# A change to a kernel

A Trainium2 kernel in Tile for eight cores. Each change is traced through the code before it is run; then its result is given, and at the end why.

## The inputs

From the reference program:

~~~python
D_MODEL = 1024
BATCH = 1
SEQ = 512
DEPTH = 1
DEC_BATCH = 1
DEC_SEQ = 256
PAST_LEN = 128
HEAD_DIM = 64
N_HEADS_A = 8
N_HEADS_B = 8
N_KV_B = 2
WIDTH_A = N_HEADS_A * HEAD_DIM
WIDTH_B = N_HEADS_B * HEAD_DIM
KV_WIDTH_B = N_KV_B * HEAD_DIM
MIX_WIDTH = WIDTH_A + WIDTH_B
DILATED_PATTERNS = ((128, 1), (512, 4), (2048, 16))
GRID_W = 64
ROPE_THETA = 10000.0
Q_BLOCK = 128
LN_EPS = 1e-5
RMS_EPS = 1e-6
NEG_BIG = -1e30
DEEPNORM_ALPHA = (2.0 * DEPTH) ** 0.25
DEEPNORM_BETA = (8.0 * DEPTH) ** -0.25
IN_SIZES = (WIDTH_A, WIDTH_A, WIDTH_A, WIDTH_A, WIDTH_B, KV_WIDTH_B, KV_WIDTH_B, WIDTH_B)
IN_WIDTH = 4 * WIDTH_A + 2 * WIDTH_B + 2 * KV_WIDTH_B
IN_SPLITS = tuple(int(v) for v in np.cumsum(IN_SIZES)[:-1])
kernel_name = "hymba_dilated_gqa_axial_encoder"
_drawn_inputs = setup_float32
def setup_float32(seed: int = 0) -> dict:
    key = jax.random.key(0)
    ks = jax.random.split(key, 8)
    x_prompt = jax.random.normal(ks[0], (BATCH, SEQ, D_MODEL), jnp.float32)
    x_sample = jax.random.normal(ks[1], (DEC_BATCH, DEC_SEQ, D_MODEL), jnp.float32)
    col_scale = np.concatenate([
        np.ones(WIDTH_A), np.ones(WIDTH_A), np.full(WIDTH_A, DEEPNORM_BETA), np.ones(WIDTH_A),
        np.ones(WIDTH_B), np.ones(KV_WIDTH_B), np.full(KV_WIDTH_B, DEEPNORM_BETA), np.ones(WIDTH_B),
    ]).astype(np.float32)
    w_in = jax.random.normal(ks[2], (DEPTH, D_MODEL, IN_WIDTH), jnp.float32) * (D_MODEL ** -0.5)
    w_in = w_in * jnp.asarray(col_scale)[None, None, :]
    w_out = jax.random.normal(ks[3], (DEPTH, MIX_WIDTH, D_MODEL), jnp.float32) * (MIX_WIDTH ** -0.5) * DEEPNORM_BETA
    q_norm = 1.0 + 0.02 * jax.random.normal(ks[4], (DEPTH, HEAD_DIM), jnp.float32)
    k_norm = 1.0 + 0.02 * jax.random.normal(ks[5], (DEPTH, HEAD_DIM), jnp.float32)
    ln_g = 1.0 + 0.02 * jax.random.normal(ks[6], (DEPTH, D_MODEL), jnp.float32)
    ln_b = 0.02 * jax.random.normal(ks[7], (DEPTH, D_MODEL), jnp.float32)
    return {"x_prompt": x_prompt, "x_sample": x_sample, "w_in": w_in, "w_out": w_out,
            "q_norm": q_norm, "k_norm": k_norm, "ln_g": ln_g, "ln_b": ln_b}
def setup_float32(seed=0):
    import zlib
    import numpy as np
    out = dict(_drawn_inputs(seed))
    spreads = {}
    factors = {'q_norm': 27.684, 'k_norm': 22.899, 'ln_g': 7.48, 'ln_b': 7.843}
    for name, (base, spread) in spreads.items():
        noise = np.random.default_rng([zlib.crc32(name.encode()), seed]).standard_normal(out[name].shape)
        drawn = base * np.exp(spread * noise) if base else spread * noise
        out[name] = __import__('jax').numpy.asarray(drawn.astype(out[name].dtype))
    for name, factor in factors.items():
        out[name] = (out[name] * factor).astype(out[name].dtype)
    return out
def setup_inputs():
    return {k: jnp.asarray(v).astype(jnp.bfloat16) for k, v in setup_float32(0).items()}
~~~

## The kernel

This version passes the check below.

~~~python
import numpy as np
import concourse.bass as bass
from concourse import mybir
AF = mybir.ActivationFunctionType
ALU = mybir.AluOpType
AX = mybir.AxisListType
BF = mybir.dt.bfloat16
F16 = mybir.dt.float16
F32 = mybir.dt.float32
ALPHA = 2.0 ** 0.25
LN_EPS = 1e-5
RMS_EPS = 1e-6
NEG_BIG = -1e30
def input_shard_spec():
    return {}
def _rope_base():
    out = np.zeros((128, 2, 2, 2, 2, 32), np.float32)
    pos = np.arange(512)
    inv64 = (1.0 / (10000.0 ** (np.arange(0, 64, 2, dtype=np.float32) / 64))).astype(np.float32)
    inv32 = (1.0 / (10000.0 ** (np.arange(0, 32, 2, dtype=np.float32) / 32))).astype(np.float32)
    ang_a = pos.astype(np.float32)[:, None] * inv64[None, :]
    row, col = (pos // 64).astype(np.float32), (pos % 64).astype(np.float32)
    ang_b = np.concatenate([row[:, None] * inv32[None, :], col[:, None] * inv32[None, :]], axis=1)
    s = 8.0 ** -0.5
    for i, ang in enumerate((ang_a, ang_b)):
        for c, fn in enumerate((np.cos, np.sin)):
            out[:, :, i, c] = (fn(ang.astype(np.float64)) * s).reshape(2, 2, 128, 32).transpose(2, 0, 1, 3)
    return out
def _mask_strip():
    p = np.arange(128)[:, None]
    u = np.arange(896)[None, :]
    d = u - 384 - p
    c = (abs(d) <= 64) * 1 + ((d % 4 == 0) & (abs(d) <= 256)) + ((d % 16 == 0) & (abs(d) <= 1024))
    return np.where(c > 0, np.log(np.maximum(c, 1)), NEG_BIG).astype(np.float32)
def kernel(tc, ins, outs):
    nc = tc.nc
    xp, xs = ins["x_prompt"][0], ins["x_sample"][0]
    w_in, w_out = ins["w_in"][0], ins["w_out"][0]
    base_np = _rope_base()
    base_d = [nc.inline_tensor(np.ascontiguousarray(base_np[:, i]), name=f"rope_base{i}") for i in range(2)]
    strip_d = nc.inline_tensor(_mask_strip(), name="mask_strip")
    comb = (np.arange(128)[:, None] % 32 == np.arange(128)[None, :] % 32) / 1024.0
    consts = np.concatenate([np.eye(128), comb], axis=1).astype(np.float32)
    consts_d = nc.inline_tensor(consts, name="eye_comb")
    pid = nc.sync.partition_id()
    ctxs = []
    def pool(cm):
        ctxs.append(cm)
        return cm.__enter__()
    cst = pool(tc.sbuf_pool(name="cst", bufs=1))
    wk = pool(tc.sbuf_pool(name="wk", bufs=3))
    ps = pool(tc.psum_pool(name="ps", bufs=1))
    xT = [cst.tile([128, 8, 256], BF, name=f"xT{i}") for i in range(3)]
    w1 = cst.tile([128, 8, 4, 64], BF, name="w1")
    w2 = cst.tile([128, 8, 4, 64], BF, name="w2")
    base = [cst.tile([128, 2, 2, 2, 32], F32, name=f"base{i}") for i in range(2)]
    strip = cst.tile([128, 896], F32, name="strip")
    ec = cst.tile([128, 256], F32, name="ec")
    wo = cst.tile([128, 8, 1024], BF, name="wo")
    gqk = cst.tile([128, 2, 64], BF, name="gqk")
    gln = cst.tile([128, 2, 256], BF, name="gln")
    xres = cst.tile([96, 1024], BF, name="xres")
    eyef, combs = ec[:, 0:128], ec[:, 128:256]
    wr = w_in.rearrange("(k p) e -> p k e", p=128)
    kvh = pid // 4
    def load_w(dst, col):
        nc.sync.dma_start(out=dst, in_=wr[:, :, bass.ds(col, 64)])
    nc.sync.dma_start_transpose(xT[0][:], xs)
    nc.gpsimd.dma_start(out=gqk[:, 0, :], in_=ins["q_norm"][:, :].to_broadcast([128, 64]))
    nc.gpsimd.dma_start(out=gqk[:, 1, :], in_=ins["k_norm"][:, :].to_broadcast([128, 64]))
    nc.sync.dma_start(out=base[0][:], in_=base_d[0][:])
    load_w(w1[:, :, 2, :], pid * 64 + 2048)
    load_w(w1[:, :, 3, :], kvh * 64 + 2560)
    load_w(w1[:, :, 0, :], pid * 64)
    load_w(w1[:, :, 1, :], pid * 64 + 512)
    nc.sync.dma_start(out=ec[:], in_=consts_d[:])
    nc.sync.dma_start_transpose(xT[1][:], xp[0:256, :])
    nc.sync.dma_start(out=strip[:], in_=strip_d[:])
    nc.sync.dma_start(out=base[1][:], in_=base_d[1][:])
    nc.sync.dma_start_transpose(xT[2][:], xp[256:512, :])
    load_w(w2[:, :, 0, :], pid * 64 + 1024)
    load_w(w2[:, :, 1, :], kvh * 64 + 2688)
    load_w(w2[:, :, 2, :], pid * 64 + 1536)
    load_w(w2[:, :, 3, :], pid * 64 + 2816)
    for h in range(2):
        nc.sync.dma_start(
            out=wo[h * 64:(h + 1) * 64, :, :],
            in_=w_out[h * 512:(h + 1) * 512, :].rearrange("(r p) e -> p r e", p=64),
        )
    nc.sync.dma_start(out=xres[0:32, :], in_=xs[bass.ds(pid * 32, 32), :])
    for c in range(2):
        nc.sync.dma_start(out=xres[32 + 32 * c:64 + 32 * c, :], in_=xp[256 * c:256 * c + 256, :][bass.ds(pid * 32, 32), :])
    for i, nm in enumerate(("ln_g", "ln_b")):
        nc.sync.dma_start(
            out=gln[:, i, :],
            in_=ins[nm][:, :].rearrange("o (j c) -> (o j) c", j=4).unsqueeze(1).to_broadcast([4, 32, 256]))
    wz = cst.tile([128, 512], BF, name="wz")
    nc.vector.memset(wz[:], 0.0)
    warm = ps.tile([128, 512], F32, name="warm", tag="s", bufs=4)
    for i in range(12):
        nc.tensor.matmul(warm[:], lhsT=wz[:, 0:128], rhs=wz[:], start=True, stop=True)
    eye16 = cst.tile([128, 128], F16, name="eye16")
    eyeb = cst.tile([128, 128], BF, name="eyeb")
    ta = [cst.tile([128, 2, 2, 2, 64], F32, name=f"ta{i}") for i in range(2)]
    tb = [cst.tile([128, 2, 2, 2, 64], F32, name=f"tb{i}") for i in range(2)]
    gp = cst.tile([128, 2, 2, 64], F32, name="gp")
    mhalf = cst.tile([128, 4], F32, name="mhalf")
    nc.gpsimd.memset(mhalf[:], -0.5)
    for s in range(2):
        for h in range(2):
            nc.gpsimd.tensor_scalar(
                out=gp[:, s, h, :].rearrange("p (f a i) -> p f a i", f=2, a=2),
                in0=gqk[:, h, :].rearrange("p (a f i) -> p f a i", f=2, a=2),
                scalar1=1.0 - 2.0 * s, scalar2=None, op0=ALU.mult)
    def tables(i):
        for cs in range(2):
            for f in range(2):
                neg = cs == 1 and f == 1
                nc.gpsimd.tensor_scalar(
                    out=ta[i][:, cs, :, :, f * 32:f * 32 + 32],
                    in0=base[i][:, 0, cs].unsqueeze(2).to_broadcast([128, 2, 2, 32]),
                    scalar1=-1.0 if neg else 1.0, scalar2=None, op0=ALU.mult)
                nc.gpsimd.tensor_tensor(
                    out=tb[i][:, cs, :, :, f * 32:f * 32 + 32],
                    in0=base[i][:, 1, cs].unsqueeze(2).to_broadcast([128, 2, 2, 32]),
                    in1=gp[:, int(neg), :, f * 32:f * 32 + 32].unsqueeze(1).to_broadcast([128, 2, 2, 32]),
                    op=ALU.mult)
    tables(0)
    nc.gpsimd.tensor_copy(eye16[:], eyef)
    nc.gpsimd.tensor_copy(eyeb[:], eyef)
    tables(1)
    ncombs = cst.tile([128, 128], F32, name="ncombs")
    nc.gpsimd.tensor_scalar(out=ncombs[:], in0=combs, scalar1=-1.0, scalar2=None, op0=ALU.mult)
    epsc = cst.tile([128, 2], F32, name="epsc")
    nc.gpsimd.memset(epsc[:, 0:1], 0.0)
    nc.gpsimd.memset(epsc[:, 1:2], LN_EPS / ALPHA ** 2 * 256.0)
    qkT = cst.tile([128, 6, 2, 128], F16, name="qkT")
    V = cst.tile([128, 6, 128], BF, name="V")
    G = cst.tile([128, 6, 128], F32, name="G")
    mixT = [cst.tile([128, 8, 32], BF, name=f"mixT{i}") for i in range(3)]
    mixR = [cst.tile([128, 8, 32], BF, name=f"mixR{i}") for i in range(3)]
    yall = [cst.tile([128, 8, 256], BF, name=f"yall{i}") for i in range(3)]
    def proj(pr, wt):
        pj = ps.tile([128, 2, 2, 128], F32, name="pj", tag="pj", bufs=2)
        for b in range(2):
            for k in range(8):
                nc.tensor.matmul(pj[:, :, b, :], lhsT=xT[pr][:, k, b * 128:b * 128 + 128],
                                 rhs=wt[:, k].rearrange("p s c -> p (s c)"), start=(k == 0), stop=(k == 7))
        return pj
    def post_qk(pr, pj):
        ti = 0 if pr == 0 else pr - 1
        pa = pj[:, 0].rearrange("p b (h c) -> p (b h) c", h=2)
        pb = pj[:, 1].rearrange("p b (h c) -> p (b h) c", h=2)
        sq = wk.tile([128, 4, 64], F32, name="sq", bufs=2)
        nc.scalar.activation(out=sq[:], in_=pb, func=AF.Square)
        ss = wk.tile([128, 4], F32, name="ss")
        nc.vector.tensor_reduce(out=ss[:], in_=sq[:], axis=AX.X, op=ALU.add)
        ms = wk.tile([128, 4], F32, name="ms")
        nc.gpsimd.tensor_scalar(out=ms[:], in0=ss[:], scalar1=1.0 / 64, scalar2=RMS_EPS, op0=ALU.mult, op1=ALU.add)
        rr = wk.tile([128, 4], F32, name="rr")
        nc.gpsimd.tensor_tensor(out=rr[:], in0=ms[:], in1=mhalf[:], op=ALU.pow)
        t = wk.tile([128, 2, 4, 2, 64], F16, name="t", bufs=2)
        tabA = ta[ti][:].rearrange("p s b h c -> p s (b h) c")
        tabB = tb[ti][:].rearrange("p s b h c -> p s (b h) c")
        def sin_part(o, x, tab):
            nc.vector.tensor_tensor(
                out=o.rearrange("p h (f c) -> p h f c", f=2)[:, :, ::-1, :],
                in0=x.rearrange("p h (f c) -> p h f c", f=2),
                in1=tab.rearrange("p h (f c) -> p h f c", f=2), op=ALU.mult)
        nc.vector.tensor_tensor(out=t[:, 0, :, 0, :], in0=pa, in1=tabA[:, 0], op=ALU.mult)
        sin_part(t[:, 1, :, 0, :], pa, tabA[:, 1])
        xb = wk.tile([128, 4, 64], F32, name="xb", bufs=2)
        for h in range(4):
            nc.scalar.activation(
                out=xb[:, h, :].rearrange("p (f a i) -> p f a i", f=2, a=2),
                in_=pb[:, h, :].rearrange("p (a f i) -> p f a i", f=2, a=2),
                func=AF.Copy, scale=rr[:, h:h + 1])
        nc.vector.tensor_tensor(out=t[:, 0, :, 1, :], in0=xb[:], in1=tabB[:, 0], op=ALU.mult)
        sin_part(t[:, 1, :, 1, :], xb[:], tabB[:, 1])
        tp = ps.tile([128, 4, 128], F32, name="tp", tag="s", bufs=4)
        for h in range(4):
            for cs in range(2):
                nc.tensor.matmul(tp[:, h, :], lhsT=t[:, cs, h].rearrange("p h c -> p (h c)"), rhs=eye16[:],
                                 start=(cs == 0), stop=(cs == 1))
        nc.scalar.copy(qkT[:, 2 * pr:2 * pr + 2].rearrange("p b h c -> p (b h) c"), tp[:])
    def post_vg(pr, pj):
        sl = slice(2 * pr, 2 * pr + 2)
        nc.scalar.activation(out=V[:, sl, :], in_=pj[:, 0], func=AF.Copy, scale=0.5 / ALPHA)
        th = wk.tile([128, 2, 128], F32, name="th", bufs=2)
        nc.scalar.activation(out=th[:], in_=pj[:, 1], func=AF.Tanh, scale=0.5)
        nc.vector.scalar_tensor_tensor(out=G[:, sl, :], in0=th[:], scalar=1.0, in1=pj[:, 1], op0=ALU.add, op1=ALU.mult)
    def softmax(b, b0, nb):
        n = nb * 128
        i = b - b0
        sA = ps.tile([128, 512], F32, name="sA", tag="s", bufs=4)
        sB = ps.tile([128, 512], F32, name="sB", tag="s", bufs=4)
        for s, r in ((sA, slice(0, 64)), (sB, slice(64, 128))):
            nc.tensor.matmul(s[:, :n].rearrange("p (b c) -> p b c", b=nb), lhsT=qkT[r, b, 0, :], rhs=qkT[r, b0:b0 + nb, 1, :],
                             start=True, stop=True)
        nm = wk.tile([128, 2], F32, name="nm")
        den = wk.tile([128, 2], F32, name="den")
        sm = wk.tile([128, 512], F32, name="sm")
        o0 = 384 - 128 * i
        nc.vector.tensor_tensor_reduce(
            out=sm[:, :n], in0=sA[:, :n], in1=strip[:, o0:o0 + n], scale=-1.0, scalar=3.0e38,
            op0=ALU.add, op1=ALU.min, accum_out=nm[:, 0:1])
        nc.vector.tensor_reduce(out=nm[:, 1:2], in_=sB[:, :n], axis=AX.X, op=ALU.max, negate=True)
        P = wk.tile([128, 2, 512], BF, name="P")
        nc.scalar.activation(out=P[:, 0, :n], in_=sm[:, :n], func=AF.Exp, scale=-1.0, bias=nm[:, 0:1], accum_out=den[:, 0:1])
        nc.scalar.activation(out=P[:, 1, :n], in_=sB[:, :n], func=AF.Exp, bias=nm[:, 1:2], accum_out=den[:, 1:2])
        rden = wk.tile([128, 2], F32, name="rden")
        nc.vector.reciprocal(rden[:], den[:])
        return P, rden
    def values(b, b0, nb, P, rden):
        tp = ps.tile([128, 2, nb, 128], BF, name="ptp", tag="pt", bufs=1)
        pt = wk.tile([128, 2, nb, 128], BF, name="pt")
        for h in range(2):
            for c in range(nb):
                nc.tensor.transpose(tp[:, h, c, :], P[:, h, c * 128:c * 128 + 128], eyeb[:])
        nc.vector.tensor_copy(pt[:], tp[:])
        O = ps.tile([128, 128], F32, name="O", tag="o", bufs=1)
        for h in range(2):
            for c in range(nb):
                nc.tensor.matmul(O[:, h * 64:h * 64 + 64], lhsT=pt[:, h, c, :], rhs=V[:, b0 + c, h * 64:h * 64 + 64],
                                 start=(c == 0), stop=(c == nb - 1))
        on = wk.tile([128, 128], F32, name="on")
        for h in range(2):
            sl = slice(h * 64, h * 64 + 64)
            nc.scalar.activation(out=on[:, sl], in_=O[:, sl], func=AF.Copy, scale=rden[:, h:h + 1])
        mix = wk.tile([128, 128], BF, name="mix")
        nc.gpsimd.tensor_tensor(out=mix[:], in0=on[:], in1=G[:, b, :], op=ALU.mult)
        mt = ps.tile([128, 128], BF, name="mt", tag="pj", bufs=2)
        nc.tensor.transpose(mt[:], mix[:], eyeb[:])
        nc.scalar.copy(mixT[b // 2][:, (b % 2) * 4:(b % 2) * 4 + 4, :].rearrange("p s c -> p (s c)"), mt[:])
    def finish(pc):
        f = ps.tile([128, 256], F32, name="f", tag="pj", bufs=2)
        for R in range(-1, 8):
            for j in range(4):
                lh = eyeb[0:96, 32 * pc:32 * pc + 32] if R < 0 else mixR[pc][:, R, :]
                rh = xres[:, 256 * j:256 * j + 256] if R < 0 else wo[:, R, 256 * j:256 * j + 256]
                nc.tensor.matmul(f[32 * j:32 * j + 32, :], lhsT=lh, rhs=rh,
                                 start=(R == -1), stop=(R == 7), skip_group_check=True)
        ms = wk.tile([128, 2], F32, name="fms")
        junk = wk.tile([128, 256], F32, name="junk")
        nc.vector.tensor_reduce(out=ms[:, 0:1], in_=f[:], axis=AX.X, op=ALU.add)
        nc.scalar.activation(out=junk[:], in_=f[:], func=AF.Square, accum_out=ms[:, 1:2])
        tot = ps.tile([128, 3], F32, name="tot", tag="o", bufs=1)
        nc.tensor.matmul(tot[:, 0:2], lhsT=combs, rhs=epsc[:], start=True, stop=False)
        nc.tensor.matmul(tot[:, 0:2], lhsT=combs, rhs=ms[:], start=False, stop=True)
        nc.tensor.matmul(tot[:, 2:3], lhsT=ncombs[:], rhs=ms[:, 0:1], start=True, stop=True)
        mv = wk.tile([128, 3], F32, name="mv")
        nc.vector.tensor_copy(mv[:], tot[:])
        nv = wk.tile([128, 1], F32, name="nv")
        nc.vector.scalar_tensor_tensor(out=nv[:], in0=mv[:, 0:1], scalar=mv[:, 2:3], in1=mv[:, 1:2], op0=ALU.mult, op1=ALU.add)
        rs = wk.tile([128, 1], F32, name="rs")
        nc.gpsimd.tensor_tensor(out=rs[:], in0=nv[:], in1=mhalf[:, 0:1], op=ALU.pow)
        y0 = wk.tile([128, 256], F32, name="y0")
        nc.vector.scalar_tensor_tensor(out=y0[:], in0=f[:], scalar=mv[:, 0:1], in1=gln[:, 0, :], op0=ALU.subtract, op1=ALU.mult)
        y = wk.tile([128, 256], BF, name="y")
        nc.vector.scalar_tensor_tensor(out=y[:], in0=y0[:], scalar=rs[:], in1=gln[:, 1, :], op0=ALU.mult, op1=ALU.add)
        return y
    def store(pc):
        dst = outs[1][0] if pc == 0 else outs[0][0][256 * (pc - 1):256 * pc, :]
        for j in range(4):
            nc.sync.dma_start(out=dst[:, 256 * j:256 * j + 256].rearrange("(r t) c -> t r c", r=8),
                              in_=yall[pc][32 * j:32 * j + 32, :, :])
    with tc.collective(replica_groups=[list(range(8))], shared_outs=[m[:] for m in mixR] + [m[:] for m in yall], sems=6) as cc:
        def a2a(pc):
            inc = cc.remote_dma_broadcast_einops(mixR[pc][:], mixT[pc][:], remote_sem=cc.sems[pc], rearrange="R P S F -> S P R F")
            cc.wait_inc(cc.sems[pc], inc, acquire=[mixR[pc][:]])
        def gather(pc, y):
            inc = cc.remote_dma_broadcast_einops(yall[pc][:], y[:], remote_sem=cc.sems[3 + pc], repeat="R P F -> S P R F")
            cc.wait_inc(cc.sems[3 + pc], inc, acquire=[yall[pc][:]])
            store(pc)
        S, P = (0, 2), (2, 4)
        post_qk(0, proj(0, w1))
        s0 = softmax(0, *S)
        post_qk(1, proj(1, w1))
        s1 = softmax(1, *S)
        post_qk(2, proj(2, w1))
        post_vg(0, proj(0, w2))
        s2 = softmax(2, *P)
        values(0, *S, *s0)
        post_vg(1, proj(1, w2))
        values(1, *S, *s1)
        a2a(0)
        post_vg(2, proj(2, w2))
        s3 = softmax(3, *P)
        values(2, *P, *s2)
        s4 = softmax(4, *P)
        values(3, *P, *s3)
        a2a(1)
        s5 = softmax(5, *P)
        values(4, *P, *s4)
        y = finish(0)
        gather(0, y)
        values(5, *P, *s5)
        a2a(2)
        y = finish(1)
        gather(1, y)
        y = finish(2)
        gather(2, y)
    for cm in reversed(ctxs):
        cm.__exit__(None, None, None)
~~~

## The check

Each version is built for the chip and then run in the instruction-level simulator with its race detector on. The run must end, and the outputs must be finite and agree with the reference within bounds. A version can fail by a data race, a semaphore race, a deadlock, NaN or inf, wrong values, a read of memory that it has not written, or a refusal by the build. The simulator fills memory that was never written with NaN and refuses most reads of bytes that still belong to an earlier tile. Tile gives a tile its slot at its first write; tiles of one tag take their slots in the order in which the code first writes them, while other ready work may be reordered; a deadlock over slots is found when the kernel is built.

## Change 1, to the kernel above

~~~diff
--- before.py
+++ after.py
@@ -11,6 +11,7 @@
 LN_EPS = 1e-5
 RMS_EPS = 1e-6
 NEG_BIG = -1e30
+ORDERED = {mybir.EngineType.PE, mybir.EngineType.Activation, mybir.EngineType.DVE, mybir.EngineType.Pool}
 def input_shard_spec():
     return {}
 def _rope_base():
@@ -36,8 +37,7 @@
     nc = tc.nc
     xp, xs = ins["x_prompt"][0], ins["x_sample"][0]
     w_in, w_out = ins["w_in"][0], ins["w_out"][0]
-    base_np = _rope_base()
-    base_d = [nc.inline_tensor(np.ascontiguousarray(base_np[:, i]), name=f"rope_base{i}") for i in range(2)]
+    base_d = nc.inline_tensor(_rope_base(), name="rope_base")
     strip_d = nc.inline_tensor(_mask_strip(), name="mask_strip")
     comb = (np.arange(128)[:, None] % 32 == np.arange(128)[None, :] % 32) / 1024.0
     consts = np.concatenate([np.eye(128), comb], axis=1).astype(np.float32)
@@ -53,7 +53,7 @@
     xT = [cst.tile([128, 8, 256], BF, name=f"xT{i}") for i in range(3)]
     w1 = cst.tile([128, 8, 4, 64], BF, name="w1")
     w2 = cst.tile([128, 8, 4, 64], BF, name="w2")
-    base = [cst.tile([128, 2, 2, 2, 32], F32, name=f"base{i}") for i in range(2)]
+    base = cst.tile([128, 2, 2, 2, 2, 32], F32, name="base")
     strip = cst.tile([128, 896], F32, name="strip")
     ec = cst.tile([128, 256], F32, name="ec")
     wo = cst.tile([128, 8, 1024], BF, name="wo")
@@ -65,10 +65,10 @@
     kvh = pid // 4
     def load_w(dst, col):
         nc.sync.dma_start(out=dst, in_=wr[:, :, bass.ds(col, 64)])
-    nc.sync.dma_start_transpose(xT[0][:], xs)
+    nc.scalar.dma_start_transpose(xT[0][:], xs)
     nc.gpsimd.dma_start(out=gqk[:, 0, :], in_=ins["q_norm"][:, :].to_broadcast([128, 64]))
     nc.gpsimd.dma_start(out=gqk[:, 1, :], in_=ins["k_norm"][:, :].to_broadcast([128, 64]))
-    nc.sync.dma_start(out=base[0][:], in_=base_d[0][:])
+    nc.scalar.dma_start(out=base[:], in_=base_d[:])
     load_w(w1[:, :, 2, :], pid * 64 + 2048)
     load_w(w1[:, :, 3, :], kvh * 64 + 2560)
     load_w(w1[:, :, 0, :], pid * 64)
@@ -76,7 +76,6 @@
     nc.sync.dma_start(out=ec[:], in_=consts_d[:])
     nc.sync.dma_start_transpose(xT[1][:], xp[0:256, :])
     nc.sync.dma_start(out=strip[:], in_=strip_d[:])
-    nc.sync.dma_start(out=base[1][:], in_=base_d[1][:])
     nc.sync.dma_start_transpose(xT[2][:], xp[256:512, :])
     load_w(w2[:, :, 0, :], pid * 64 + 1024)
     load_w(w2[:, :, 1, :], kvh * 64 + 2688)
@@ -97,7 +96,7 @@
     wz = cst.tile([128, 512], BF, name="wz")
     nc.vector.memset(wz[:], 0.0)
     warm = ps.tile([128, 512], F32, name="warm", tag="s", bufs=4)
-    for i in range(12):
+    for i in range(22):
         nc.tensor.matmul(warm[:], lhsT=wz[:, 0:128], rhs=wz[:], start=True, stop=True)
     eye16 = cst.tile([128, 128], F16, name="eye16")
     eyeb = cst.tile([128, 128], BF, name="eyeb")
@@ -106,23 +105,23 @@
     gp = cst.tile([128, 2, 2, 64], F32, name="gp")
     mhalf = cst.tile([128, 4], F32, name="mhalf")
     nc.gpsimd.memset(mhalf[:], -0.5)
-    for s in range(2):
-        for h in range(2):
-            nc.gpsimd.tensor_scalar(
+    for h in range(2):
+        for s in range(2):
+            nc.scalar.activation(
                 out=gp[:, s, h, :].rearrange("p (f a i) -> p f a i", f=2, a=2),
-                in0=gqk[:, h, :].rearrange("p (a f i) -> p f a i", f=2, a=2),
-                scalar1=1.0 - 2.0 * s, scalar2=None, op0=ALU.mult)
+                in_=gqk[:, h, :].rearrange("p (a f i) -> p f a i", f=2, a=2),
+                func=AF.Copy, scale=1.0 - 2.0 * s)
     def tables(i):
         for cs in range(2):
             for f in range(2):
                 neg = cs == 1 and f == 1
-                nc.gpsimd.tensor_scalar(
+                nc.scalar.activation(
                     out=ta[i][:, cs, :, :, f * 32:f * 32 + 32],
-                    in0=base[i][:, 0, cs].unsqueeze(2).to_broadcast([128, 2, 2, 32]),
-                    scalar1=-1.0 if neg else 1.0, scalar2=None, op0=ALU.mult)
-                nc.gpsimd.tensor_tensor(
+                    in_=base[:, i, 0, cs].unsqueeze(2).to_broadcast([128, 2, 2, 32]),
+                    func=AF.Copy, scale=-1.0 if neg else 1.0)
+                nc.vector.tensor_tensor(
                     out=tb[i][:, cs, :, :, f * 32:f * 32 + 32],
-                    in0=base[i][:, 1, cs].unsqueeze(2).to_broadcast([128, 2, 2, 32]),
+                    in0=base[:, i, 1, cs].unsqueeze(2).to_broadcast([128, 2, 2, 32]),
                     in1=gp[:, int(neg), :, f * 32:f * 32 + 32].unsqueeze(1).to_broadcast([128, 2, 2, 32]),
                     op=ALU.mult)
     tables(0)
@@ -140,100 +139,114 @@
     mixT = [cst.tile([128, 8, 32], BF, name=f"mixT{i}") for i in range(3)]
     mixR = [cst.tile([128, 8, 32], BF, name=f"mixR{i}") for i in range(3)]
     yall = [cst.tile([128, 8, 256], BF, name=f"yall{i}") for i in range(3)]
-    def proj(pr, wt):
-        pj = ps.tile([128, 2, 2, 128], F32, name="pj", tag="pj", bufs=2)
-        for b in range(2):
-            for k in range(8):
-                nc.tensor.matmul(pj[:, :, b, :], lhsT=xT[pr][:, k, b * 128:b * 128 + 128],
-                                 rhs=wt[:, k].rearrange("p s c -> p (s c)"), start=(k == 0), stop=(k == 7))
-        return pj
-    def post_qk(pr, pj):
-        ti = 0 if pr == 0 else pr - 1
-        pa = pj[:, 0].rearrange("p b (h c) -> p (b h) c", h=2)
-        pb = pj[:, 1].rearrange("p b (h c) -> p (b h) c", h=2)
-        sq = wk.tile([128, 4, 64], F32, name="sq", bufs=2)
-        nc.scalar.activation(out=sq[:], in_=pb, func=AF.Square)
-        ss = wk.tile([128, 4], F32, name="ss")
-        nc.vector.tensor_reduce(out=ss[:], in_=sq[:], axis=AX.X, op=ALU.add)
-        ms = wk.tile([128, 4], F32, name="ms")
-        nc.gpsimd.tensor_scalar(out=ms[:], in0=ss[:], scalar1=1.0 / 64, scalar2=RMS_EPS, op0=ALU.mult, op1=ALU.add)
-        rr = wk.tile([128, 4], F32, name="rr")
-        nc.gpsimd.tensor_tensor(out=rr[:], in0=ms[:], in1=mhalf[:], op=ALU.pow)
-        t = wk.tile([128, 2, 4, 2, 64], F16, name="t", bufs=2)
-        tabA = ta[ti][:].rearrange("p s b h c -> p s (b h) c")
-        tabB = tb[ti][:].rearrange("p s b h c -> p s (b h) c")
-        def sin_part(o, x, tab):
-            nc.vector.tensor_tensor(
-                out=o.rearrange("p h (f c) -> p h f c", f=2)[:, :, ::-1, :],
-                in0=x.rearrange("p h (f c) -> p h f c", f=2),
-                in1=tab.rearrange("p h (f c) -> p h f c", f=2), op=ALU.mult)
-        nc.vector.tensor_tensor(out=t[:, 0, :, 0, :], in0=pa, in1=tabA[:, 0], op=ALU.mult)
-        sin_part(t[:, 1, :, 0, :], pa, tabA[:, 1])
-        xb = wk.tile([128, 4, 64], F32, name="xb", bufs=2)
-        for h in range(4):
-            nc.scalar.activation(
-                out=xb[:, h, :].rearrange("p (f a i) -> p f a i", f=2, a=2),
-                in_=pb[:, h, :].rearrange("p (a f i) -> p f a i", f=2, a=2),
-                func=AF.Copy, scale=rr[:, h:h + 1])
-        nc.vector.tensor_tensor(out=t[:, 0, :, 1, :], in0=xb[:], in1=tabB[:, 0], op=ALU.mult)
-        sin_part(t[:, 1, :, 1, :], xb[:], tabB[:, 1])
-        tp = ps.tile([128, 4, 128], F32, name="tp", tag="s", bufs=4)
-        for h in range(4):
-            for cs in range(2):
-                nc.tensor.matmul(tp[:, h, :], lhsT=t[:, cs, h].rearrange("p h c -> p (h c)"), rhs=eye16[:],
-                                 start=(cs == 0), stop=(cs == 1))
-        nc.scalar.copy(qkT[:, 2 * pr:2 * pr + 2].rearrange("p b h c -> p (b h) c"), tp[:])
+    def proj_tile():
+        return ps.tile([128, 2, 2, 128], F32, name="pj", tag="pj", bufs=3)
+    def proj(pj, pr, wt, b):
+        for k in range(8):
+            nc.tensor.matmul(pj[:, :, b, :], lhsT=xT[pr][:, k, b * 128:b * 128 + 128],
+                             rhs=wt[:, k].rearrange("p s c -> p (s c)"), start=(k == 0), stop=(k == 7))
+    def sin_part(o, x, tab):
+        nc.vector.tensor_tensor(
+            out=o.rearrange("p h (f c) -> p h f c", f=2)[:, :, ::-1, :],
+            in0=x.rearrange("p h (f c) -> p h f c", f=2),
+            in1=tab.rearrange("p h (f c) -> p h f c", f=2), op=ALU.mult)
+    class Post:
+        def __init__(self, pr, pj):
+            self.pr = pr
+            ti = 0 if pr == 0 else pr - 1
+            self.pa = pj[:, 0].rearrange("p b (h c) -> p (b h) c", h=2)
+            self.pb = pj[:, 1].rearrange("p b (h c) -> p (b h) c", h=2)
+            self.tabA = ta[ti][:].rearrange("p s b h c -> p s (b h) c")
+            self.tabB = tb[ti][:].rearrange("p s b h c -> p s (b h) c")
+            self.t = wk.tile([128, 2, 4, 2, 64], F16, name="t")
+        def head(self):
+            sq = wk.tile([128, 4, 64], F32, name="sq", bufs=2)
+            nc.scalar.activation(out=sq[:], in_=self.pb, func=AF.Square)
+            ss = wk.tile([128, 4], F32, name="ss")
+            nc.vector.tensor_reduce(out=ss[:], in_=sq[:], axis=AX.X, op=ALU.add)
+            ms = wk.tile([128, 4], F32, name="ms")
+            nc.gpsimd.tensor_scalar(out=ms[:], in0=ss[:], scalar1=1.0 / 64, scalar2=RMS_EPS, op0=ALU.mult, op1=ALU.add)
+            self.rr = wk.tile([128, 4], F32, name="rr")
+            nc.gpsimd.tensor_tensor(out=self.rr[:], in0=ms[:], in1=mhalf[:], op=ALU.pow)
+            nc.vector.tensor_tensor(out=self.t[:, 0, :, 0, :], in0=self.pa, in1=self.tabA[:, 0], op=ALU.mult)
+            sin_part(self.t[:, 1, :, 0, :], self.pa, self.tabA[:, 1])
+        def scale(self):
+            self.xb = wk.tile([128, 4, 64], F32, name="xb", bufs=2)
+            for h in range(4):
+                nc.scalar.activation(
+                    out=self.xb[:, h, :].rearrange("p (f a i) -> p f a i", f=2, a=2),
+                    in_=self.pb[:, h, :].rearrange("p (a f i) -> p f a i", f=2, a=2),
+                    func=AF.Copy, scale=self.rr[:, h:h + 1])
+        def rot(self):
+            nc.vector.tensor_tensor(out=self.t[:, 0, :, 1, :], in0=self.xb[:], in1=self.tabB[:, 0], op=ALU.mult)
+            sin_part(self.t[:, 1, :, 1, :], self.xb[:], self.tabB[:, 1])
+        def turn(self):
+            tp = ps.tile([128, 4, 128], F32, name="tp", tag="s", bufs=3)
+            for h in range(4):
+                for cs in range(2):
+                    nc.tensor.matmul(tp[:, h, :], lhsT=self.t[:, cs, h].rearrange("p h c -> p (h c)"), rhs=eye16[:],
+                                     start=(cs == 0), stop=(cs == 1))
+            nc.scalar.copy(qkT[:, 2 * self.pr:2 * self.pr + 2].rearrange("p b h c -> p (b h) c"), tp[:])
     def post_vg(pr, pj):
         sl = slice(2 * pr, 2 * pr + 2)
         nc.scalar.activation(out=V[:, sl, :], in_=pj[:, 0], func=AF.Copy, scale=0.5 / ALPHA)
         th = wk.tile([128, 2, 128], F32, name="th", bufs=2)
         nc.scalar.activation(out=th[:], in_=pj[:, 1], func=AF.Tanh, scale=0.5)
         nc.vector.scalar_tensor_tensor(out=G[:, sl, :], in0=th[:], scalar=1.0, in1=pj[:, 1], op0=ALU.add, op1=ALU.mult)
-    def softmax(b, b0, nb):
-        n = nb * 128
-        i = b - b0
-        sA = ps.tile([128, 512], F32, name="sA", tag="s", bufs=4)
-        sB = ps.tile([128, 512], F32, name="sB", tag="s", bufs=4)
-        for s, r in ((sA, slice(0, 64)), (sB, slice(64, 128))):
-            nc.tensor.matmul(s[:, :n].rearrange("p (b c) -> p b c", b=nb), lhsT=qkT[r, b, 0, :], rhs=qkT[r, b0:b0 + nb, 1, :],
-                             start=True, stop=True)
-        nm = wk.tile([128, 2], F32, name="nm")
-        den = wk.tile([128, 2], F32, name="den")
-        sm = wk.tile([128, 512], F32, name="sm")
-        o0 = 384 - 128 * i
-        nc.vector.tensor_tensor_reduce(
-            out=sm[:, :n], in0=sA[:, :n], in1=strip[:, o0:o0 + n], scale=-1.0, scalar=3.0e38,
-            op0=ALU.add, op1=ALU.min, accum_out=nm[:, 0:1])
-        nc.vector.tensor_reduce(out=nm[:, 1:2], in_=sB[:, :n], axis=AX.X, op=ALU.max, negate=True)
-        P = wk.tile([128, 2, 512], BF, name="P")
-        nc.scalar.activation(out=P[:, 0, :n], in_=sm[:, :n], func=AF.Exp, scale=-1.0, bias=nm[:, 0:1], accum_out=den[:, 0:1])
-        nc.scalar.activation(out=P[:, 1, :n], in_=sB[:, :n], func=AF.Exp, bias=nm[:, 1:2], accum_out=den[:, 1:2])
-        rden = wk.tile([128, 2], F32, name="rden")
-        nc.vector.reciprocal(rden[:], den[:])
-        return P, rden
-    def values(b, b0, nb, P, rden):
-        tp = ps.tile([128, 2, nb, 128], BF, name="ptp", tag="pt", bufs=1)
-        pt = wk.tile([128, 2, nb, 128], BF, name="pt")
-        for h in range(2):
-            for c in range(nb):
-                nc.tensor.transpose(tp[:, h, c, :], P[:, h, c * 128:c * 128 + 128], eyeb[:])
-        nc.vector.tensor_copy(pt[:], tp[:])
-        O = ps.tile([128, 128], F32, name="O", tag="o", bufs=1)
-        for h in range(2):
-            for c in range(nb):
-                nc.tensor.matmul(O[:, h * 64:h * 64 + 64], lhsT=pt[:, h, c, :], rhs=V[:, b0 + c, h * 64:h * 64 + 64],
-                                 start=(c == 0), stop=(c == nb - 1))
-        on = wk.tile([128, 128], F32, name="on")
-        for h in range(2):
-            sl = slice(h * 64, h * 64 + 64)
-            nc.scalar.activation(out=on[:, sl], in_=O[:, sl], func=AF.Copy, scale=rden[:, h:h + 1])
-        mix = wk.tile([128, 128], BF, name="mix")
-        nc.gpsimd.tensor_tensor(out=mix[:], in0=on[:], in1=G[:, b, :], op=ALU.mult)
-        mt = ps.tile([128, 128], BF, name="mt", tag="pj", bufs=2)
-        nc.tensor.transpose(mt[:], mix[:], eyeb[:])
-        nc.scalar.copy(mixT[b // 2][:, (b % 2) * 4:(b % 2) * 4 + 4, :].rearrange("p s c -> p (s c)"), mt[:])
+    class Attn:
+        def __init__(self, b):
+            self.b = b
+            self.b0, self.nb = (0, 2) if b < 2 else (2, 4)
+            self.n = self.nb * 128
+        def scores(self):
+            b, b0, nb, n = self.b, self.b0, self.nb, self.n
+            self.s = []
+            for r in (slice(0, 64), slice(64, 128)):
+                s = ps.tile([128, 512], F32, name="s", tag="s", bufs=3)
+                nc.tensor.matmul(s[:, :n].rearrange("p (b c) -> p b c", b=nb), lhsT=qkT[r, b, 0, :],
+                                 rhs=qkT[r, b0:b0 + nb, 1, :], start=True, stop=True)
+                self.s.append(s)
+        def softmax(self):
+            n = self.n
+            sA, sB = self.s
+            nm = wk.tile([128, 2], F32, name="nm")
+            self.den = wk.tile([128, 2], F32, name="den")
+            sm = wk.tile([128, 512], F32, name="sm")
+            o0 = 384 - 128 * (self.b - self.b0)
+            nc.vector.tensor_tensor_reduce(
+                out=sm[:, :n], in0=sA[:, :n], in1=strip[:, o0:o0 + n], scale=-1.0, scalar=3.0e38,
+                op0=ALU.add, op1=ALU.min, accum_out=nm[:, 0:1])
+            nc.vector.tensor_reduce(out=nm[:, 1:2], in_=sB[:, :n], axis=AX.X, op=ALU.max, negate=True)
+            self.P = wk.tile([128, 2, 512], BF, name="P")
+            nc.scalar.activation(out=self.P[:, 0, :n], in_=sm[:, :n], func=AF.Exp, scale=-1.0, bias=nm[:, 0:1], accum_out=self.den[:, 0:1])
+            nc.scalar.activation(out=self.P[:, 1, :n], in_=sB[:, :n], func=AF.Exp, bias=nm[:, 1:2], accum_out=self.den[:, 1:2])
+        def turn(self):
+            self.rden = wk.tile([128, 2], F32, name="rden")
+            nc.vector.reciprocal(self.rden[:], self.den[:])
+            tp = ps.tile([128, 2, self.nb, 128], BF, name="ptp", tag="pt", bufs=1)
+            self.pt = wk.tile([128, 2, self.nb, 128], BF, name="pt")
+            for h in range(2):
+                for c in range(self.nb):
+                    nc.tensor.transpose(tp[:, h, c, :], self.P[:, h, c * 128:c * 128 + 128], eyeb[:])
+            nc.vector.tensor_copy(self.pt[:], tp[:])
+        def values(self):
+            O = ps.tile([128, 128], F32, name="O", tag="o", bufs=1)
+            for h in range(2):
+                for c in range(self.nb):
+                    nc.tensor.matmul(O[:, h * 64:h * 64 + 64], lhsT=self.pt[:, h, c, :],
+                                     rhs=V[:, self.b0 + c, h * 64:h * 64 + 64], start=(c == 0), stop=(c == self.nb - 1))
+            self.mix = wk.tile([128, 128], BF, name="mix")
+            for h in range(2):
+                sl = slice(h * 64, h * 64 + 64)
+                nc.vector.scalar_tensor_tensor(out=self.mix[:, sl], in0=O[:, sl], scalar=self.rden[:, h:h + 1],
+                                               in1=G[:, self.b, sl], op0=ALU.mult, op1=ALU.mult)
+        def out(self):
+            b = self.b
+            mt = ps.tile([128, 128], BF, name="mt", tag="pj", bufs=3)
+            nc.tensor.transpose(mt[:], self.mix[:], eyeb[:])
+            nc.scalar.copy(mixT[b // 2][:, (b % 2) * 4:(b % 2) * 4 + 4, :].rearrange("p s c -> p (s c)"), mt[:])
     def finish(pc):
-        f = ps.tile([128, 256], F32, name="f", tag="pj", bufs=2)
+        f = ps.tile([128, 256], F32, name="f", tag="pj", bufs=3)
         for R in range(-1, 8):
             for j in range(4):
                 lh = eyeb[0:96, 32 * pc:32 * pc + 32] if R < 0 else mixR[pc][:, R, :]
@@ -272,33 +285,79 @@
             inc = cc.remote_dma_broadcast_einops(yall[pc][:], y[:], remote_sem=cc.sems[3 + pc], repeat="R P F -> S P R F")
             cc.wait_inc(cc.sems[3 + pc], inc, acquire=[yall[pc][:]])
             store(pc)
-        S, P = (0, 2), (2, 4)
-        post_qk(0, proj(0, w1))
-        s0 = softmax(0, *S)
-        post_qk(1, proj(1, w1))
-        s1 = softmax(1, *S)
-        post_qk(2, proj(2, w1))
-        post_vg(0, proj(0, w2))
-        s2 = softmax(2, *P)
-        values(0, *S, *s0)
-        post_vg(1, proj(1, w2))
-        values(1, *S, *s1)
-        a2a(0)
-        post_vg(2, proj(2, w2))
-        s3 = softmax(3, *P)
-        values(2, *P, *s2)
-        s4 = softmax(4, *P)
-        values(3, *P, *s3)
-        a2a(1)
-        s5 = softmax(5, *P)
-        values(4, *P, *s4)
-        y = finish(0)
-        gather(0, y)
-        values(5, *P, *s5)
-        a2a(2)
-        y = finish(1)
-        gather(1, y)
-        y = finish(2)
-        gather(2, y)
+        at = [Attn(b) for b in range(6)]
+        pq = [proj_tile() for _ in range(3)]
+        po = [Post(i, pq[i]) for i in range(3)]
+        with tc.manual_schedule(engines=ORDERED):
+            for b in range(2):
+                proj(pq[0], 0, w1, b)
+            po[0].head()
+            for b in range(2):
+                proj(pq[1], 1, w1, b)
+            po[0].scale()
+            po[1].head()
+            po[0].rot()
+            proj(pq[2], 2, w1, 0)
+            po[0].turn()
+            at[0].scores()
+            proj(pq[2], 2, w1, 1)
+            po[1].scale()
+            at[0].softmax()
+            po[1].rot()
+            at[1].scores()
+            po[2].head()
+            po[1].turn()
+            at[1].softmax()
+            pv = [None] * 3
+            pv[0] = proj_tile()
+            for b in range(2):
+                proj(pv[0], 0, w2, b)
+            po[2].scale()
+            po[2].rot()
+            post_vg(0, pv[0])
+            po[2].turn()
+            at[2].scores()
+            at[0].turn()
+            pv[1] = proj_tile()
+            for b in range(2):
+                proj(pv[1], 1, w2, b)
+            at[2].softmax()
+            at[1].turn()
+            at[0].values()
+            post_vg(1, pv[1])
+            at[0].out()
+            at[3].scores()
+            at[1].values()
+            pv[2] = proj_tile()
+            for b in range(2):
+                proj(pv[2], 2, w2, b)
+            at[1].out()
+            a2a(0)
+            at[3].softmax()
+            post_vg(2, pv[2])
+            at[2].turn()
+            at[4].scores()
+            at[2].values()
+            at[4].softmax()
+            at[2].out()
+            at[3].turn()
+            at[5].scores()
+            at[3].values()
+            at[5].softmax()
+            at[3].out()
+            a2a(1)
+            at[4].turn()
+            y0 = finish(0)
+            at[4].values()
+            at[5].turn()
+            at[4].out()
+            at[5].values()
+            at[5].out()
+            a2a(2)
+            y1 = finish(1)
+            gather(0, y0)
+            gather(1, y1)
+            y2 = finish(2)
+            gather(2, y2)
     for cm in reversed(ctxs):
         cm.__exit__(None, None, None)
~~~

### Trace

1. The diff, in order:
   - `ORDERED` names four engines.
   - `base_d` and `base` each merge into one tensor, [128,2,2,2,2,32].
   - `xT[0]` and `base` load from the scalar queue, and the `base[1]` load goes.
   - Warm-up goes from 12 to 22 matmuls; its tile line stays as context.
   - `gp` and `ta` move to ScalarE, `tb` to VectorE.
   - `proj` takes a tile and one `b`. Tag `pj` goes from 2 to 3 bufs in `proj_tile`, `mt` and `f`. Tag `s` goes from 4 to 3 in `tp` and the scores.
   - `Post` and `Attn` split the old functions; `t` gets the pool's 3 bufs; `on` goes and `mix` is formed on VectorE from PSUM.
   - The body runs under `tc.manual_schedule`, with `gather(0, y0)` after `finish(1)`.

2. Does the merged table keep its meaning? `_rope_base` fills `out[:, :, i, c]` with (128,2,2,32), so axis 1 is the position pair, axis 2 the angle kind, axis 3 cos/sin. The old `base_np[:, i]` picked the pair, then `[:, 0, cs]`. The new `base[:, i, 0, cs]` picks the same (128,2,32) block. The single DMA fills all 256 floats per partition before either `tables` call. Closed.

3. Transposes now start from two queues: `nc.scalar.dma_start_transpose(xT[0][:], xs)` and `nc.sync` for `xT[1]` and `xT[2]`. The Trainium skill's DMA page says two transposing streams in flight together silently corrupt both outputs. Tile serializes transposing DMAs on different descriptor streams, so the hazard is ordered.

4. Operands of the moved builders. `gp` is a ScalarE Copy, bf16 SBUF to fp32 SBUF, scale 1 or -1, the same (f a i) permutation; all four (s,h) blocks are written before `tb` reads them. `ta` takes scale -1 only at cs=1, f=1, as before. `tb` has two SBUF inputs starting at partition 0. Each output is at most [128,2,2,32]. Legal.

5. PSUM accumulation across the split `proj`. `pj` is 2·2·128·4 = 2048 bytes, one bank. For `pq[2]`, b=0 ends at k=7, then `po[0].turn()` and `at[0].scores()` write other banks, then b=1 starts. Its start clears the bank's bits but not its data, and b=0 accumulates no more. `po[2].head()` reads afterwards. No loss.

6. Fixed order and `pj` slots, taken as 3: pq0, pq1, pq2, pv0, pv1, mt0, pv2, mt1, mt2, mt3, f0, mt4, mt5, f1, f2.
   - pv0 needs pq0, whose last read is `po[0].scale()`, earlier. pv1 needs `po[1].scale()`; mt0 needs `po[2].scale()`; pv2 needs `post_vg(0)`; all earlier.
   - mt3 needs no slot that is still held. f1 needs f0, whose readers sit inside `finish(0)`.
   No cycle.

7. Tag `s`, if it had three slots: warm, tp0, s0A, s0B, s1A, s1B, tp1, tp2, s2A, s2B, and so on. s1A needs tp0's copy; s1B needs s0A's softmax; tp1 needs s0B's. Later, s3B needs s2A, s4B needs s3A and s5B needs s4A, each read by a softmax printed before it. Three slots would not deadlock. Four would not either, as far as order goes.

8. SBUF rotations. P3 reuses P0 after `at[0].turn()`; P4 and P5 follow `at[1].turn()` and `at[2].turn()`. rden3 follows `at[0].values()`. xb2 follows `po[0].rot()`. `t` has three tiles in three slots. These close.

9. Data order: `at[2].scores()` reads qkT blocks 2 to 5 after `po[1].turn()` and `po[2].turn()`. `at[2].values()` reads V blocks 2 to 5 after `post_vg(1)` and `post_vg(2)`. The new `mix` has one PSUM tensor input `O`, SBUF `G`, fp32 scalar `rden` and bf16 SBUF output: one PSUM input, within the VectorE rule. The formula is still O·rden·G.

10. Collectives: every core issues a2a 0, 1, 2 and gather 0, 1, 2 in one order, each on its own semaphore. `finish(0)` follows `a2a(0)`, and `mix` has left Pool, so later Pool work waits only on inputs already ordered. How `wait_inc` picks its engine is not printed. No cycle shows.

11. The PSUM total. Before: `s` 4, `pj` 2, `pt` 1, `o` 1, which is 8 banks. Each tile takes a padded bank: scores 2048 bytes, `pj` 2048, `ptp` at nb=4 2·4·128·2 = 2048. Now `pj` is 3, `pt` 1, `o` 1, so 5 banks, leaving 3 for `s`.
    But is every `s` tile at 3? `tp` and the scores say `bufs=3`. The context line `warm = ps.tile([128, 512], F32, name="warm", tag="s", bufs=4)` was not altered, comes first of that tag, and still asks for 4. The tag's request is thus 4 at one call and 3 at the rest.

12. Resolving that disagreement: tiles of one tag share `bufs` slots. With the first or the largest request honoured, the total is 4+3+1+1 = 9 banks, 18 KiB against 16 KiB per partition. If the builder insists that one tag have one count, it refuses at the first `tp`. Only taking the later 3 gives 8 banks. Which rule applies is not printed; two of three readings end at the build.

13. Weighing: arithmetic, slot order and operands otherwise close. The fault met first is the unmatched `bufs=4` on `warm` while `pj` took the fourth bank. The forecast is a refusal by the build over PSUM slots, with a pass left if the later count prevails.

Verdict before the run: the build refuses it (chance of passing: 30 in 100).

### Result

The version was refused by the build.

~~~text
AssertionError: In a pool, same tags must have the same bufs, align_bytes and offset, but bufs 3 != 4 or align_bytes 32 != 32 or offset None != None for s
~~~

## Trying a fix

Steps 11 and 12 found it: the message's tag s gets bufs 4 from the unchanged `warm` line and bufs 3 from `tp`, the first later call of that tag. Align_bytes 32 and offset None agree on both sides. With `pj` at 3, `warm` must ask for 3.

~~~diff
--- before.py
+++ after.py
@@ -96,5 +96,5 @@
     wz = cst.tile([128, 512], BF, name="wz")
     nc.vector.memset(wz[:], 0.0)
-    warm = ps.tile([128, 512], F32, name="warm", tag="s", bufs=4)
+    warm = ps.tile([128, 512], F32, name="warm", tag="s", bufs=3)
     for i in range(22):
         nc.tensor.matmul(warm[:], lhsT=wz[:, 0:128], rhs=wz[:], start=True, stop=True)
~~~

Every tile of tag s then asks for 3, and PSUM holds 3 + 3 + 1 + 1 = 8 banks. The slot orders of steps 6 and 7 close with three slots each. What remains is what the refusal hid: the fixed order over four engines, with collectives and DMAs issued from ScalarE and Pool beside it, and `y0` held across `finish(1)`. A deadlock or a race there is possible, yet none shows in the code. Chance of passing: 77 in 100.

The patched version passed the check.

The run confirms the cause: with `bufs=3` on `warm`, the build accepts the pool and the patched version passes the whole check, though it was not run on a chip. The patch cures the fault for the check, and shows that three slots in `s` and in `pj` suffice. It gives up nothing of the change, which already had three slots at every other tile of the tag.

## Why change 1 failed

The rule comes from the message: in one pool, tiles of the same tag must have the same `bufs`. The message does not name the call; `tp` in `po[0].turn()` is the likely one. Before the change `warm`, `tp`, `sA` and `sB` all said 4, with `pj` at 2, so the tag was uniform and the banks came to 8. Keeping 4 for `s` everywhere beside the new `pj` would make 9 (not run).

On a chip. The build refuses this version, so no program exists and nothing reaches a chip.

The trace in hindsight. The forecast before change 1 was right. Step 11 decided it; step 12 named the refusal at the first `tp`, but as one of three possible readings, which was a guess about the builder. The message settles that doubt: unequal counts are refused outright. Step 13 put the refusal down to "PSUM slots", and to `pj` having taken "the fourth bank"; the assertion compares counts, not a total of banks. The pass of the patched version settles steps 6, 7 and 10 for the check: no deadlock was found. Step 10 left open how `wait_inc` picks an engine; by default it executes nothing and holds none. Step 2 miscounted: the merged `base` holds 2·2·2·2·32 = 512 floats per partition, not 256; the single DMA still fills them all, so its conclusion stands.

To carry over. When a change alters the `bufs`, `align_bytes` or `offset` of a shared tag, list every `tile()` call with that tag in the same pool, including calls on context lines outside the rewritten code, and check that all give the same values.
